# A change to a kernel

A Trainium2 kernel in Tile. Each change is traced through the code before it is run; then its result is given, and at the end why.

## The inputs

From the reference program:

~~~python
D_MODEL = 1024
BATCH = 1
SEQ = 512
DEPTH = 2
N_HEADS = 16
HEAD_DIM = D_MODEL // N_HEADS
D_FF = -(-8 * D_MODEL // (3 * 256)) * 256
N_A_LAYERS = DEPTH // 2
N_B_LAYERS = DEPTH - N_A_LAYERS
BLOCK = 128
ROPE_THETA = 10000.0
NORM_EPS = 1e-6
DILATED_BRANCHES = ((128, 1), (512, 4), (2048, 16))
DEPTH_2 = 1
HG_HEADS = 4
HG_KDIM = 128
HG_VDIM = 128
HG_KWIDTH = HG_HEADS * HG_KDIM
HG_WIDTH = HG_HEADS * HG_VDIM
DA_HEADS = 4
DA_HEAD_DIM = 64
DA_WIDTH = DA_HEADS * 2 * DA_HEAD_DIM
MIX_WIDTH = HG_WIDTH + DA_WIDTH
IN_SIZES = (HG_KWIDTH, HG_KWIDTH, HG_WIDTH, HG_WIDTH, DA_WIDTH, DA_WIDTH, DA_WIDTH)
IN_WIDTH = sum(IN_SIZES)
D_FF_2 = -(-8 * D_MODEL // (3 * 256)) * 256
CHUNK = 64
Q_BLOCK = 128
EPS = 1e-6
N_MOD = 6
_drawn_inputs = setup_inputs
def setup_inputs(seed=0):
    out = dict(first_inputs(seed))
    for name, value in second_inputs(seed + 1).items():
        if name != "x":
            out[name + "_2"] = value
    return out
def setup_inputs(seed=0):
    import zlib
    import numpy as np
    out = dict(_drawn_inputs(seed))
    spreads = {}
    factors = {'norm_mix': 3.272,
     'norm_kv': 8.0,
     'norm_ffn': 2.922,
     'norm_final': 2.708,
     'b_ada_2': 4.443,
     'norm1_w_2': 7.539,
     'hgrn_gnorm_w_2': 8.0,
     'diff_lambda_k1_2': 4.634,
     'diff_lambda_q2_2': 64.0,
     'diff_lambda_k2_2': 64.0,
     'diff_subln_w_2': 64.0,
     'norm2_w_2': 8.0,
     'final_norm_w_2': 7.678}
    for name, (base, spread) in spreads.items():
        noise = np.random.default_rng([zlib.crc32(name.encode()), seed]).standard_normal(out[name].shape)
        drawn = base * np.exp(spread * noise) if base else spread * noise
        out[name] = __import__('jax').numpy.asarray(drawn.astype(out[name].dtype))
    for name, factor in factors.items():
        out[name] = (out[name] * factor).astype(out[name].dtype)
    return out
~~~

## The kernel

This version passes the check below. Parts that the changes do not touch are left out, as marked.

~~~python
import math
from contextlib import ExitStack
import numpy as np
import concourse.bass as bass
import concourse.tile as tile
from concourse import mybir
from concourse._compat import with_exitstack
FT = mybir.dt.float32
FR = mybir.dt.float32r
U8 = mybir.dt.uint8
I32 = mybir.dt.int32
AF = mybir.ActivationFunctionType
OP = mybir.AluOpType
P = 128
T = 512
D = 1024
KT = 8
NTB = 4
FF = 2816
NF = FF // P
HALF = NF // 2
EPS = 1e-6
NEG = -1.0e30
UNIT = 16
LATE = 2
ORDER_IN = (("f", 0), ("va", 0), ("a", 0), ("f", 1), ("vh", 0), ("a", 1), ("va", 1), ("a", 2), ("f", 2), ("a", 3), ("f", 3),
            ("vh", 1), ("g", 0), ("g", 1), ("g", 2), ("g", 3))
ORDER2 = (4, 5, 0, 1, 6, 2, 7, 3)
LAT = 0.2
RAWBUFS = 2
QKBUFS = 2
VZBUFS = 2
AHEAD = 0.4
VEC = {}
_o = 0
for _n, _w in (("norm_mix0", 8), ("norm_mix1", 8), ("norm_kv", 8), ("norm_ffn0", 8), ("norm_ffn1", 8),
               ("norm_final", 8), ("norm1", 8), ("norm2", 8), ("final", 8), ("c", 8), ("b_ada", 48),
               ("gnorm", 1), ("subln", 1), ("lb", 8), ("lam", 256)):
    VEC[_n] = (_o, _w)
    _o += _w
NVEC = _o
CST = {"tri": 0, "nones": 1, "mask0": 2, "ident": 3}
def weight_plan():
    tiles = []
    gains = {}
    def gain(name, width, i0):
        for hu in range(i0 // 8, len(tiles) // 8):
            gains[hu] = (name, width)
    def form_a(name, m_list, nk=KT, k0=0, c0=0):
        for m in m_list:
            for k in range(nk):
                tiles.append((name, (k0 + k) * P, c0 + m * P))
    def form_b(name, c0):
        for k in range(KT):
            for j in range(4):
                tiles.append((name, k * P, c0 + j * P))
    def pair_k(name, ca, cb):
        for k in range(KT):
            for c in (ca, cb):
                tiles.append((name, k * P, c))
    def out_proj(name, order):
        for ks in (order[:KT - LATE], order[KT - LATE:]):
            for m in range(KT):
                for k in ks:
                    tiles.append((name, k * P, m * P))
    def ffn(g, u, d):
        for half in range(2):
            for f in range(half * HALF, (half + 1) * HALF):
                form_a(g, [f])
                form_a(u, [f])
            form_a(d, range(8), nk=HALF, k0=half * HALF)
    for p in range(8):
        if p:
            form_a("w_qkv_a", [p])
            form_a("w_qkv_a", [p], c0=D)
        else:
# ... lines 77 to 79 left out
    ffn("w_gate0", "w_up0", "w_down0")
    while len(tiles) % UNIT:
        tiles.append(None)
    for p in range(8):
        i = len(tiles)
# ... lines 85 to 92 left out
    for what, h in ORDER_IN:
        if what == "f":
            form_a("w_in_2", [h], c0=512)
            form_a("w_in_2", [h], c0=0)
        elif what == "a":
            form_a("w_in_2", [h], c0=2048)
            form_a("w_in_2", [h], c0=2560)
        elif what == "g":
            form_a("w_in_2", [h], c0=1536)
        else:
# ... lines 103 to 107 left out
PLAN, GAINS = weight_plan()
NTILES = len(PLAN)
NUNITS = -(-NTILES // UNIT)
LNEXP = "natural_log_exp_and_others"
SILU = "silu_and_others"
SIGMOID = "sigmoid_and_others"
TABLES = {AF.Exp: LNEXP, AF.Ln: LNEXP, AF.Silu: SILU, AF.Sigmoid: SIGMOID}
class Pool:
    def __init__(self, core, pool):
        self.core, self.pool, self.rings = core, pool, {}
    def tile(self, shape, dtype, name, bufs=1, tag=None):
        t = self.pool.tile(shape, dtype, name=name, tag=tag or name, bufs=bufs)
        ring = self.rings.setdefault(tag or name, [])
        ring.append(t.tensor.name)
        if len(ring) > bufs:
            self.core.inherit(t.tensor.name, ring[-1 - bufs])
        return t
class Core:
    def __init__(self, nc):
        self.nc = nc
        self.pe_t = 0.0
        self.act_t = 0.0
        self.dve_t = 0.0
        self.dma_t = 0.0
        self.flags = {}
        self.free = list(range(8))
        self.held = []
        self.threads = []
        self.spans = {}
        self.table = None
    def _span(self, ap):
        w = ap.ap[0][0]
        lo = ap.offset % w
        hi = lo + 1 + sum(s * (n - 1) for s, n in tuple(ap.ap)[1:])
        name = ap.tensor.name
        if ap.space == bass.MemoryType.PSUM:
            lo, hi = lo // 512 * 512, -(-hi // 512) * 512
        return name, lo, hi
    def inherit(self, name, old):
        t = [max(w, r) for _, _, w, r, _, _ in self.spans.pop(old, [])]
        if t:
            self.spans[name] = [(0, 1 << 30, 0.0, max(t), None, None)]
    def _ready(self, eng, outs, ins):
        t = 0.0
        for aps, write in ((outs, True), (ins, False)):
            for ap in aps:
                name, lo, hi = self._span(ap)
                psum = ap.space == bass.MemoryType.PSUM
                for a, b, w, r, we, re in self.spans.get(name, ()):
                    if a < hi and lo < b:
                        if we != eng:
                            t = max(t, w)
                        if (write or psum) and re != eng:
                            t = max(t, r)
        return t
    def _done(self, eng, outs, ins, t):
        for aps, write in ((ins, False), (outs, True)):
            for ap in aps:
                name, lo, hi = self._span(ap)
                kept = [e for e in self.spans.get(name, ()) if not (lo <= e[0] and e[1] <= hi and (write or e[4] is None
                                                                     and e[3] < t))]
                if not write:
                    kept = [e for e in kept if not (e[0] == lo and e[1] == hi and e[4] is None and e[5] == eng)]
                kept.append((lo, hi, t, 0.0, eng, None) if write else (lo, hi, 0.0, t, None, eng))
                self.spans[name] = kept
    def _run(self, eng, cost, outs, ins):
        t = max(getattr(self, eng), self._ready(eng, outs, ins)) + cost
        setattr(self, eng, t)
        self._done(eng, outs, ins, t + LAT)
        return t + LAT
    def mm(self, out, lhsT, rhs, start, stop, n=512, group=True):
        self.nc.tensor.matmul(out, lhsT, rhs, start=start, stop=stop, skip_group_check=not group)
        n = max(n, 16)
        cost = max(n / 600.0, 0.213) if rhs.dtype == FT else max(n / 2400.0, 0.105)
        return self._run("pe_t", cost + 0.003, [out], [lhsT, rhs])
    def tr(self, out, in_, ident):
        self.nc.tensor.transpose(out, in_, ident)
        return self._run("pe_t", 0.108, [out], [in_])
    def act(self, out, in_, func, n=512, **kw):
        need = TABLES.get(func)
        if need and need != self.table:
            self.preload(need)
        self.nc.scalar.activation(out, in_, func, **kw)
        aps = [kw[k] for k in ("scale", "bias") if k in kw and not isinstance(kw[k], float)]
        outs = [out] + ([kw["accum_out"]] if "accum_out" in kw else [])
        src = 0.05 if in_.space == bass.MemoryType.PSUM else 0.095
        return self._run("act_t", n / 1200.0 + src + (0.09 if aps else 0.0) + 0.09 * (len(outs) - 1), outs, [in_] + aps)
    def preload(self, name):
        if self.table == name:
            return
        self.table = name
        if name != SIGMOID:
            self.nc.scalar.preload_act_table_set(name)
        self.act_t = max(self.act_t, self.pe_t) + 1.28
    def _dve(self, n, rate, outs, ins):
        return self._run("dve_t", n / rate + 0.065 if n > 16 else 0.2, outs, ins)
    def tt(self, out, a, b, op, n=512):
        self.nc.vector.tensor_tensor(out, a, b, op)
        return self._dve(n, 960.0, [out], [a, b])
    def ts(self, out, a, s1, s2, op0, op1=None, n=512, fast=True):
        if op1 is None:
            self.nc.vector.tensor_scalar(out, a, s1, None, op0)
        else:
            self.nc.vector.tensor_scalar(out, a, s1, s2, op0, op1)
        aps = [x for x in (s1, s2) if x is not None and not isinstance(x, (int, float))]
        return self._dve(n + (125 if aps and n > 16 else 0), 1920.0 if fast else 960.0, [out], [a] + aps)
    def stt(self, out, a, s, b, op0, op1, n=512):
        self.nc.vector.scalar_tensor_tensor(out, a, s, b, op0, op1)
        return self._dve(n + (0 if isinstance(s, float) else 58), 960.0, [out],
                         [a, b] + ([] if isinstance(s, float) else [s]))
    def ttr(self, out, a, b, s, first, op0, op1, acc, n=512):
        self.nc.vector.tensor_tensor_reduce(out, a, b, s, first, op0, op1, acc)
        return self._dve(n, 960.0, [out, acc], [a, b])
    def where(self, out, mask, a, n=512):
        self.nc.vector.copy_predicated(out, mask, a)
        return self._dve(n, 960.0, [out], [a, mask, out])
    def recip(self, out, a):
        self.nc.vector.reciprocal(out, a)
        return self._dve(16, 960.0, [out], [a])
    def copy(self, out, a, n=512):
        self.nc.vector.tensor_copy(out, a)
        return self._dve(n, 960.0, [out], [a])
    def dma(self, out, a, kb, sbuf=False):
        self.nc.sync.dma_start(out, a)
        t = max(self.dma_t, self._ready("dma_t", [out], [a] if sbuf else []) + 1.4, self.pe_t + 1.4) + kb / 360.0
        self.dma_t = t
        self._done("dma_t", [out], [a] if sbuf else [], t + 1.6)
        return t + 1.6
    def now(self):
        return self.pe_t + LAT
    def there(self, *aps):
        t = self._ready("pe_t", (), aps)
        if t > self.pe_t:
            yield t
    def set(self, flag, t=0.0):
        self.flags[flag] = t
    def get(self, *flags):
        for f in flags:
            if f not in self.flags:
                yield f
        t = max(self.flags[f] for f in flags)
        if t > self.pe_t:
            yield t
    def alloc(self, n=1):
        if len(self.free) < n:
            yield lambda: len(self.free) >= n
        got, self.free = self.free[:n], self.free[n:]
        t = max((max(e[2], e[3]) for b in got for e in self.spans.get(self.psum, ()) if e[0] <= b * 512 < e[1]),
                default=0.0)
        if t > self.pe_t:
            yield t
        return got
    def reserve(self, banks):
        self.held = [b for b in banks if b not in self.free]
        self.free = [b for b in self.free if b not in banks]
    def release(self, banks):
        self.free += [b for b in banks if b not in self.held]
        self.held = [b for b in self.held if b not in banks]
    def spawn(self, gen, prio=10):
        th = [prio, len(self.threads), gen, None, 0.0]
        self.threads.append(th)
    def run(self, main):
        self.spawn(main, 1000)
        live = self.threads
        while live:
            ready = []
            for th in live:
                c = th[3]
                if c is None or (c in self.flags if isinstance(c, str) else c()):
                    ready.append(th)
            assert ready, ([(th[0], th[3]) for th in live], self.free)
            now = [th for th in ready if th[4] <= self.pe_t]
            if now:
                th = min(now, key=lambda q: (q[0], q[1]))
            else:
                th = min(ready, key=lambda q: q[4])
                self.pe_t = th[4]
            th[3], th[4] = None, 0.0
            try:
                r = next(th[2])
            except StopIteration:
                live.remove(th)
                continue
            if isinstance(r, (int, float)):
                th[4] = r
            else:
                th[3] = r
@with_exitstack
def kernel_body(ctx: ExitStack, tc, wst, wada, xT, vec, cst, rope, bias1, alibi, hmask, out):
    nc = tc.nc
    E = Core(nc)
    ctx.enter_context(tc.manual_schedule())
    persist = ctx.enter_context(tc.tile_pool(name="persist", bufs=1))
    wpool = Pool(E, ctx.enter_context(tc.tile_pool(name="wpool", bufs=1)))
    tmp = Pool(E, ctx.enter_context(tc.tile_pool(name="tmp", bufs=1)))
    psum = ctx.enter_context(tc.tile_pool(name="psum", bufs=1, space=bass.MemoryType.PSUM))
    ps = psum.tile([P, 8, 512], FT, name="ps")
    E.psum = ps.tensor.name
    h = persist.tile([P, KT, T], FT, name="h")
    xh = persist.tile([P, KT, T], FR, name="xh")
    xl = persist.tile([P, KT, T], FR, name="xl")
    vt = persist.tile([P, NVEC], FT, name="vt")
    ident = persist.tile([P, P], FT, name="ident")
    cr = persist.tile([P, 4, P], FR, name="cr")
    ones = persist.tile([P, 1], FT, name="ones")
    mod = persist.tile([P, 48], FT, name="mod")
    sc = persist.tile([P, KT], FT, name="sc")
    acc = persist.tile([P, T], FT, name="acc")
    acc2 = persist.tile([P, T], FT, name="acc2")
    rb = persist.tile([P, T], FT, name="rb")
    rc = persist.tile([P, 4, NTB], FT, name="rc")
    gv = persist.tile([P, 64], FT, name="gv")
    def V(name, k=0, n=1):
        o, _ = VEC[name]
        return vt[:, o + k:o + k + n]
    def C(name):
        return cr[:, CST[name], :]
    raw, half_hi, half_lo, pending = {}, {}, {}, {}
    state = {"loaded": 0, "prepped": 0, "i": 0}
    NHALF = -(-NTILES // 8)
    def load_unit(split=1):
        u = state["loaded"]
        t = wpool.tile([P, UNIT * P], FT, name="wraw", bufs=RAWBUFS)
        n = min(UNIT, NTILES - u * UNIT) * P
        s = n // split
        for i in range(split):
            E.dma(t[:, i * s:(i + 1) * s], wst[u, :, i * s:(i + 1) * s], s / 2)
        raw[u] = t
        state["loaded"] += 1
    def finish(hu):
        while pending[hu]:
            if pending[hu][0][0] > E.pe_t:
                yield pending[hu][0][0]
            else:
                lower(hu)
    def lower(hu):
        _, op, args, w = pending[hu].pop(0)
        op(*args, n=w)
    def prep_half(split=1):
        hu = state["prepped"]
        t0 = hu * 8
        u, b = divmod(hu, 2)
        n = min(8, NTILES - t0) * P
        src = raw[u][:, b * 1024:b * 1024 + n]
        hi = wpool.tile([P, 1024], FR, name="whi", bufs=3)
        lo = wpool.tile([P, 1024], FR, name="wlo", bufs=3)
        g = GAINS.get(hu)
        name, w = g or (None, n // split)
        todo = pending[hu] = []
        for i in range(n // w):
            c = slice(i * w, (i + 1) * w)
            if g:
                v = V(name, PLAN[t0 + i * (w // P)][1] // P)
                d = E.act(hi[:, c], src[:, c], AF.Copy, scale=v, n=w)
                todo.append((d, E.stt, (lo[:, c], src[:, c], v, hi[:, c].bitcast(FT), OP.mult, OP.subtract), w))
            else:
                d = E.act(hi[:, c], src[:, c], AF.Copy, n=w)
                todo.append((d, E.tt, (lo[:, c], src[:, c], hi[:, c].bitcast(FT), OP.subtract), w))
        E.spawn(finish(hu), 8)
        half_hi[hu], half_lo[hu] = hi, lo
        state["prepped"] += 1
    def wtile(i, n=1, look=2, top=NHALF - 1):
        hu = i // 8
        while state["prepped"] <= min(hu + look, top):
            while state["loaded"] <= min(state["prepped"] // 2 + RAWBUFS - 1, NUNITS - 1):
                load_unit()
            prep_half()
        while pending[hu]:
            lower(hu)
        o = (i % 8) * P
        return half_hi[hu][:, o:o + n * P], half_lo[hu][:, o:o + n * P]
    def take(n):
        i = state["i"]
        state["i"] += n
        return i
    def skip_to_unit():
        state["i"] = -(-state["i"] // UNIT) * UNIT
    HALVES = (slice(0, T // 2), slice(T // 2, T))
    FULL = slice(0, T)
    def xs(k):
        return xh[:, k, :], xl[:, k, :]
    def mm3(o, w, x, first, last, n=T):
        E.mm(o, w[0], x[0], first, False, n=n)
        E.mm(o, w[0], x[1], False, False, n=n)
        E.mm(o, w[1], x[0], False, last, n=n)
    def frees(flag):
        return lambda k: E.set(f"{flag}{k}", E.now())
    def gemm_a(bank, i0, x=xs, nk=KT, stride=1, look=2, top=NHALF - 1, cols=FULL, hook=None, need=None, ks=None):
        n = cols.stop - cols.start
        ks = ks or range(nk)
        for k in ks:
            if need:
                yield from E.get(f"{need}{k}")
            a, b = x(k)
            w = wtile(i0 + k * stride, look=look, top=top)
            yield from E.there(*w, a[:, cols], b[:, cols])
            mm3(ps[:, bank, cols], w, (a[:, cols], b[:, cols]), k == ks[0], k == ks[-1], n)
            if hook:
                hook(k)
            yield
    def gemm_two(banks, i0, hook=None, need=None, sk=1, sm=KT, halves=None):
        for t, cols in enumerate(halves or (FULL,)):
            for k in range(KT):
                if hook:
                    hook(k)
                if need:
                    yield from E.get(f"{need}{k}_{t}" if halves else f"{need}{k}")
                for y in range(2):
                    w = wtile(i0 + sk * k + sm * y, look=2 - y if sm > 1 else 2)
                    yield from E.there(*w, xh[:, k, cols], xl[:, k, cols])
                    mm3(ps[:, banks[y], cols], w, (xh[:, k, cols], xl[:, k, cols]), k == 0, k == KT - 1,
# ... lines 419 to 434 left out
    def split_hi(k, gain=None):
        if gain is None:
            return E.act(xh[:, k, :], h[:, k, :], AF.Copy)
        return E.act(xh[:, k, :], h[:, k, :], AF.Copy, scale=V(gain, k))
    def split_lo(k, gain=None):
        if gain is None:
            return E.tt(xl[:, k, :], h[:, k, :], xh[:, k, :].bitcast(FT), OP.subtract)
        return E.stt(xl[:, k, :], h[:, k, :], V(gain, k), xh[:, k, :].bitcast(FT), OP.mult, OP.subtract)
    def square(a, k, gain=None, c=FULL):
        n = c.stop - c.start
        if k == 0:
            q = a[:, c]
        elif n == T:
            q = tmp.tile([P, T], FT, name="sq", bufs=2)
        else:
            q = tmp.tile([P, n], FT, name="sqh", bufs=4)
        if gain is None:
            return q, E.act(q, h[:, k, c], AF.Square, n=n)
        return q, E.act(q, h[:, k, c], AF.Square, scale=V(gain, k), n=n)
    SPLIT = {"L2": KT - 2, "Z": KT - 2, "F2": 0}
    def update(m, bank, tag, x=True, gain=None, scale=None, gain2=None, after=None, t=None):
        c = FULL if t is None else HALVES[t]
        n = c.stop - c.start
        if scale is None:
            d = E.tt(h[:, m, c], ps[:, bank, c], h[:, m, c], OP.add, n=n)
        else:
            d = E.stt(h[:, m, c], ps[:, bank, c], scale(m), h[:, m, c], OP.mult, OP.add, n=n)
        E.release([bank])
        if tag is None:
            return
        yield d
        if x and after is None:
            d1 = split_hi(m, gain)
            yield d1
            d1 = split_lo(m, gain)
            E.set(f"{tag}x{m}", d1)
        if m:
            yield from E.get(f"{tag}a{m - 1}" + (f"_{t}" if t is not None and m > SPLIT[tag] else ""))
        q, d = square(acc, m, c=c)
        if gain2:
            q2, d2 = square(acc2, m, gain2, c)
        yield d
        if m:
            d = E.tt(acc[:, c], acc[:, c], q, OP.add, n=n)
        if gain2:
            yield d2
            if m:
                d = E.tt(acc2[:, c], acc2[:, c], q2, OP.add, n=n)
        E.set(f"{tag}a{m}" + ("" if t is None else f"_{t}"), d)
        if x and after is not None:
            yield from E.get(f"{after}{m}")
            d1 = split_hi(m, gain)
# ... lines 487 to 489 left out
    ALL = tuple(range(NTB))
    BLOCKS = ((0, 1), (2, 3))
    def col_sums(src, bank, tbs=ALL, c0=0):
        for tb in tbs:
            E.mm(ps[:, bank, c0 + tb:c0 + tb + 1], src[:, tb * P:(tb + 1) * P], ones, True, True, n=16)
    def rsqrt_cols(dst, m, n=NTB):
        t = tmp.tile([P, 3, n], FT, name="rs", bufs=4)
        yield E.act(t[:, 0], m, AF.Ln, n=4)
        yield E.act(t[:, 1], t[:, 0], AF.Exp, scale=-0.5, n=4)
        E.tt(t[:, 2], t[:, 1], t[:, 1], OP.mult, n=4)
        E.tt(t[:, 2], t[:, 2], m, OP.mult, n=4)
        E.ts(t[:, 2], t[:, 2], -0.5, 1.5, OP.mult, OP.add, n=4)
        yield E.tt(dst, t[:, 1], t[:, 2], OP.mult, n=4)
    def rstd_cols(dst, src, bank, width, tbs=ALL):
        col_sums(src, bank, tbs)
        yield E.now()
        n = len(tbs)
        m = tmp.tile([P, n], FT, name="ms", bufs=4)
        yield E.ts(m, ps[:, bank, tbs[0]:tbs[0] + n], 1.0 / width, EPS, OP.mult, OP.add, n=4)
        yield from rsqrt_cols(dst, m, n)
    def bcast(src, bank, tbs=ALL):
        for i, tb in enumerate(tbs):
            E.tr(ps[:, bank, tb * P:(tb + 1) * P], src[:, i:i + 1].to_broadcast([P, P]), ident)
    def norm(tag, cols, banks=None, table=None, gate=None):
        yield from E.get(f"{tag}a{KT - 1}")
        if gate:
            yield from E.get(gate)
        b = banks or (yield from E.alloc())
        preload()
        yield from rstd_cols(rc[:, 0], acc, b[0], D)
        if table:
            preload(table)
        E.set(cols, E.pe_t)
        bcast(rc[:, 0], b[0])
        yield E.now()
        E.set(f"{tag}rb", E.act(rb, ps[:, b[0], :], AF.Copy))
        if banks is None:
            E.release(b)
    def preload(name=LNEXP):
        E.preload(name)
    KEYS = (((1, 0), (3, 384)), ((2, 0),), ((0, 0),))
    QRYS = (((2, 0), (0, 384)), ((1, 0),), ((3, 0),))
    GW = (512, 256, 512)
    KPOS = {j: (g, c0) for g, bl in enumerate(KEYS) for j, c0 in bl}
    ZB = ((0, 1), (2,), (3, 4))
    def zv(g, hd, c0, c1):
        if g == 1:
            return ps[:, 2, hd * 256 + c0:hd * 256 + c1]
        return ps[:, ZB[g][hd], c0:c1]
    def zview(g):
        if g == 1:
            return ps[:, 2, :].rearrange("p (hd n) -> p hd n", hd=2)
        return ps[:, ZB[g][0]:ZB[g][0] + 2, :]
    def make_pad(pool):
        t = pool.tile([P, 2, 2, P], FR, name="pad")
        nc.gpsimd.memset(t.bitcast(FT), 0.0)
        return t
    def fill_pad(pad, hi, lo, c0):
        for i, a in enumerate((hi, lo)):
            for hd in range(2):
                r = slice(hd * 64, hd * 64 + 64)
                if i:
                    d = E.copy(pad[r, i, hd, :], a[r, c0:c0 + P], n=P)
                else:
                    E.act(pad[r, i, hd, :], a[r, c0:c0 + P], AF.Copy, n=P)
        return d
    PASSES = ((0, 0), (0, 1), (1, 0))
    def out_operand(tag, o, flags, xfree, order=tuple(range(KT))):
        def add_k(k):
            yield from E.get(*flags[k], f"{xfree}{k}")
            yield E.act(xh[:, k, :], o[:, k, :], AF.Copy)
            E.set(f"{tag}k{k}", E.tt(xl[:, k, :], o[:, k, :], xh[:, k, :].bitcast(FT), OP.subtract))
        for k in order:
            E.spawn(add_k(k), 5)
    def out_proj(tag, upd, order=tuple(range(KT)), scale=None, halves=None):
        def partial(m, b):
            yield E.now()
            if scale is None:
                E.tt(h[:, m, :], ps[:, b, :], h[:, m, :], OP.add)
            else:
                E.stt(h[:, m, :], ps[:, b, :], scale(m), h[:, m, :], OP.mult, OP.add)
            E.release([b])
        early, late = order[:KT - LATE], order[KT - LATE:]
# ... lines 573 to 584 left out
        i += KT * len(early)
        for t, cols in enumerate(halves or (FULL,)):
            n = cols.stop - cols.start
            for m0 in range(0, KT, 4):
# ... lines 589 to 602 left out
    def ffn(tag, pool, explicit, upd, split=False):
        ph = [pool.tile([P, T], FR, name=f"ph{i}") for i in range(HALF)]
        pl = [pool.tile([P, T], FR, name=f"pl{i}") for i in range(HALF)]
        def act_chain(half, f, bg, bu):
            if half:
                yield from E.get(f"{tag}d{f}")
            s = pool.tile([P, T], FT, name="fs", bufs=2)
# ... lines 610 to 612 left out
            else:
                yield from E.get(f"{tag}rb")
                g = pool.tile([P, T], FT, name="fg", bufs=2)
                u = pool.tile([P, T], FT, name="fu", bufs=2)
# ... lines 617 to 622 left out
            yield d
            yield E.act(ph[f], s, AF.Copy)
            E.set(f"{tag}p{half}_{f}", E.tt(pl[f], s, ph[f].bitcast(FT), OP.subtract))
        for half in range(2):
            for f in range(HALF):
# ... lines 628 to 645 left out
                for m in range(last, KT):
                    b = yield from E.alloc()
                    yield from gemm_a(b[0], i + (m - last) * HALF, lambda k: (ph[k], pl[k]), nk=HALF, cols=HALVES[t],
                                      top=NHALF - 1 if t else (i + (KT - last) * HALF - 1) // 8)
                    E.spawn(upd(m, b[0], half, t), 3)
    E.dma(h[:, 0, :], xT[:, 0, :], 256)
    load_unit(split=4)
    E.dma(vt, vec, 200)
    E.dma(h[:, 1, :], xT[:, 1, :], 256)
    craw = tmp.tile([P, 4, P], FT, name="craw", tag="sq", bufs=2)
    E.dma(craw, cst, 256)
    E.dma(h[:, 2, :], xT[:, 2, :], 256)
    load_unit()
    for k in range(3, KT):
        E.dma(h[:, k, :], xT[:, k, :], 256)
    nc.vector.memset(ones, 1.0)
    preload()
    def evac_v(tag, pool, p, bank, vz, keep=False):
        yield from E.get(f"{tag}0rb")
        f = pool.tile([P, T], FT, name="vT", bufs=2)
        d = E.tt(f, ps[:, bank, :], rb, OP.mult)
        E.release([] if keep else [bank])
        if keep:
            E.set("Az1_-1", d)
        yield d
        if p >= VZBUFS:
            yield from E.get(f"{tag}pv{p - VZBUFS}")
        b = yield from E.alloc()
        for j in range(NTB):
            E.tr(ps[:, b[0], j * P:(j + 1) * P], f[:, j * P:(j + 1) * P], ident)
        yield E.now()
        t = vz[p] = pool.tile([P, NTB, 4, 64], FR, name="vz", bufs=VZBUFS)
        z = ps[:, b[0], :].rearrange("p (j hd e) -> p j hd e", j=NTB, hd=2)
        hi = t[:, :, 0:4:3, :]
        yield E.act(hi, z, AF.Copy)
        d = E.tt(t[:, :, 1:3, :], z, hi.bitcast(FT), OP.subtract)
        E.release(b)
        E.set(f"{tag}v{p}", d)
    def pv(tag, pool, p, w, vz, o):
        def evac(hd, bank):
            yield E.now()
            r, x = slice(hd * 64, hd * 64 + 64), slice(64 - hd * 64, 128 - hd * 64)
            t = pool.tile([P, T], FT, name="pvt")
            yield E.act(t[r, :], ps[x, bank, :], AF.Copy)
            d = E.tt(o[r, p, :], ps[r, bank, :], t[r, :], OP.add)
            E.release([bank])
            E.set(f"{tag}o{p}_{hd}", d)
        yield from E.get(f"{tag}w0_{p}", f"{tag}v{p}")
        for hd in range(2):
            b = yield from E.alloc()
            for x, j in enumerate((1, 3, 2, 0)):
                g, c0 = KPOS[j]
                yield from E.get(f"{tag}w{g}_{p}", f"{tag}v{p}")
                n = T - P * j
                for y in range(2):
                    E.mm(ps[:, b[0], j * P:], vz[p][:, j, 2 * hd:2 * hd + 2, :].rearrange("p x e -> p (x e)"),
                         w[g][y][:, hd, c0:c0 + n], not x and not y, True, n=n, group=False)
            if hd:
                E.set(f"{tag}pv{p}", E.now())
            E.spawn(evac(hd, b[0]), 4)
    def attention0(pool):
        o = pool.tile([P, KT, T], FT, name="o")
        vz, pad = {}, make_pad(pool)
        qk = {}
        def evac_qk(p, which, bank, scale, keep=False):
            yield from E.get("A0rb")
            f = pool.tile([P, T], FT, name="qkf", bufs=2)
            d = E.stt(f, ps[:, bank, :], scale, rb, OP.mult, OP.mult)
            E.release([] if keep else [bank])
            if keep:
                E.set("Az2_-1", d)
            yield d
            if p >= QKBUFS:
                yield from E.get(f"Aqk{p - QKBUFS}")
            hi = pool.tile([P, T], FR, name=which + "hi", bufs=QKBUFS)
            lo = pool.tile([P, T], FR, name=which + "lo", bufs=QKBUFS)
            qk[which, p] = (hi, lo)
            yield E.act(hi, f, AF.Copy)
            d = E.tt(lo, f, hi.bitcast(FT), OP.subtract)
            if which == "k":
                yield d
                if p:
                    yield from E.get(f"Aqk{p - 1}")
                d = fill_pad(pad, hi, lo, 2 * P)
            E.set(f"A{which}{p}", d)
        def first_hook(k):
            if k == 0:
                for kk in range(2):
                    split_hi(kk, "norm_mix0")
                    E.set(f"A0x{kk}", split_lo(kk, "norm_mix0"))
                E.act(cr, craw, AF.Copy)
                E.copy(ident, craw[:, 3, :], n=P)
            if k + 2 < KT:
# ... lines 739 to 741 left out
            if k:
                d = E.tt(acc, acc, q, OP.add)
            E.set(f"A0a{k}", d)
        def pair(p):
# ... lines 746 to 748 left out
            def chain(g):
# ... lines 750 to 752 left out
                t = e[g] = pool.tile([P, 2, GW[g]], FT, name=f"e{g}")
                yield E.ts(t.bitcast(I32), z[g].bitcast(I32), 0x7FFFFFFF, None, OP.bitwise_and, n=n, fast=False)
                yield E.act(t, t, AF.Exp, scale=-1.0, n=n)
                yield E.act(t, t, AF.Ln, bias=1.0, n=n)
                yield E.stt(t, z[g], 0.0, t, OP.max, OP.add, n=n)
                if p:
                    yield from E.get(f"Asp{g}_{p - 1}")
                hi = pool.tile([P, 2, GW[g]], FR, name=f"sph{g}")
                lo = pool.tile([P, 2, GW[g]], FR, name=f"spl{g}")
                sp[g] = (hi, lo)
                yield E.act(hi, t, AF.Copy, n=n)
                E.set(f"As{g}_{p}", E.tt(lo, t, hi.bitcast(FT), OP.subtract, n=n))
            def weights(g):
                n = 2 * GW[g]
# ... lines 767 to 774 left out
                hi = pool.tile([P, 2, GW[g]], FR, name=("wh0", "wh1", "sph2")[g])
                lo = pool.tile([P, 2, GW[g]], FR, name=("wl0", "wl1", "spl2")[g])
                w[g] = (hi, lo)
                yield E.act(hi, e[g], AF.Copy, n=n)
                d = E.tt(lo, e[g], hi.bitcast(FT), OP.subtract, n=n)
                E.set(f"Ae{g}_{p}")
                E.set(f"Aw{g}_{p}", d)
            def suffix(j):
                g, c0 = KPOS[j]
                for hd in range(2):
                    for j2 in range(3, j - 1, -1):
                        g2, c2 = KPOS[j2]
                        n = T - P * j2
                        for i in range(2):
                            E.mm(zv(g, hd, c0 + P * (j2 - j), c0 + T - P * j),
                                 C("tri") if j2 == j else C("nones"), sp[g2][i][:, hd, c2:c2 + n],
                                 False, True, n=n, group=False)
            yield from E.get(f"Aq{p}", f"Ak{p}")
            q, kk = qk["q", p], qk["k", p]
            for g, blocks in enumerate(KEYS):
                yield from E.get(f"Az{g}_{p - 1}")
                for a, b in PASSES:
                    for j, c0 in blocks:
                        for hd in range(2):
# ... lines 799 to 801 left out
                            if g == 1:
                                st, mv, first = pad[:, a, hd, :], q[b][:, j * P:], first and not hd
                            E.mm(zv(g, hd, c0, c0 + T - P * j), st, mv, first, False, n=T - P * j, group=False)
                for j, c0 in blocks:
# ... lines 806 to 822 left out
            E.set(f"Asp2_{p}", E.now())
        state["i"] = 0
        prep_half(split=2)
        E.reserve(range(5))
# ... lines 827 to 829 left out
        for p in range(8):
            if p == 0:
# ... lines 832 to 835 left out
                E.spawn(pair(p), 10 + p)
            for which, scale in (("q", 0.125), ("k", 1.0))[:2 * (p > 0)]:
                if p >= QKBUFS:
                    yield from E.get(f"Aqk{p - QKBUFS}")
                early = (p, which) == (1, "q")
                b = (3,) if early else (yield from E.alloc())
                yield from gemm_a(b[0], take(KT))
                E.spawn(evac_qk(p, which, b[0], scale, early), 4)
                if which == "k":
                    E.spawn(pair(p), 10 + p)
# ... lines 846 to 848 left out
            yield from gemm_a(b[0], take(KT), hook=frees("Ax") if p == 7 else None)
            E.spawn(evac_v("A", pool, p, b[0], vz, not p), 4)
        yield from out_proj("O0", lambda m, b, t: update(m, b, "F0", gain="norm_ffn0", after="O0r"))
    def ada(pool):
        tiles = []
        def load():
            i = len(tiles)
            if i < 6 * KT:
                wt = pool.tile([P, D], FT, name="adaw", bufs=4)
                E.dma(wt, wada[i // KT, i % KT], 512)
                tiles.append(wt)
        yield from E.get("F0rb")
        for _ in range(3):
            load()
        yield E.pe_t + 15.0
        yield E.act(sc, V("c", 0, KT), AF.Silu, n=8)
        for j in range(6):
            a = pool.tile([P, D], FT, name="adacc", bufs=2)
            for k in range(KT):
# ... lines 868 to 870 left out
                else:
                    d = E.stt(a, tiles[i], sc[:, k:k + 1], a, OP.mult, OP.add, n=D)
                load()
                yield max(E.pe_t + 4.0, d)
            b = yield from E.alloc(2)
            for y in range(2):
                E.mm(ps[0:1, b[y], :], ones, a[:, y * 512:(y + 1) * 512], True, True)
            yield E.now()
            row = pool.tile([1, D], FT, name="adar", bufs=2)
            for y in range(2):
                d = E.act(row[:, y * 512:(y + 1) * 512], ps[0:1, b[y], :], AF.Copy)
                E.release([b[y]])
            r8 = pool.tile([KT, P], FT, name="ada8", bufs=2)
# ... lines 884 to 886 left out
            yield E.now()
            E.tt(mod[:, j * 8:j * 8 + 8], ps[:, b[0], 0:8], V("b_ada", j * 8, 8), OP.add, n=8)
            E.release(b)
        E.set("mod", E.now())
    X0 = (0, 4, 6)
    def softmax_rows(s, g, z, bias, mx, den):
        d = 0.0
        c = X0[g]
        for i, c0 in QRYS[g]:
            n = P * (i + 1)
            for hd in range(2):
                d = E.ttr(s[:, hd, c0:c0 + n], z(hd, c0, c0 + n), bias[:, T - n:], 1.0, 2 * NEG, OP.add,
                          OP.max, mx[:, c:c + 1], n=n)
                c += 1
# ... lines 901 to 913 left out
    def attention1(pool):
        o = pool.tile([P, KT, T], FT, name="o")
        vz, pad = {}, make_pad(pool)
        bias = pool.tile([P, T], FT, name="bias")
        rp = pool.tile([P, 2, T], FT, name="rp")
# ... lines 919 to 921 left out
        def evac_qk(p, which, bank, scale, x):
# ... lines 923 to 925 left out
            f = pool.tile([P, T], FT, name="rf", bufs=2)
            fs = pool.tile([P, T], FT, name="rfs", bufs=2)
            t1 = pool.tile([P, T], FT, name="rt", bufs=2)
# ... lines 929 to 939 left out
            hi = pool.tile([P, T], FR, name=which + "hi", bufs=2)
            lo = pool.tile([P, T], FR, name=which + "lo", bufs=2)
# ... lines 942 to 951 left out
        def rope_scale():
            yield from E.get("B0rb")
            for i in range(2):
                d = E.tt(rp[:, i, :], rp[:, i, :], rb, OP.mult)
            E.set("Brope", d)
        def pair(p):
            last = p == 7
            mx = pool.tile([P, 8], FT, name="mx", bufs=2)
            den = pool.tile([P, 8], FT, name="den", bufs=2)
            s, w = [None] * 3, [None] * 3
            def rows(g):
                s[g] = pool.tile([P, 2, GW[g]], FT, name=f"s{g}")
# ... lines 964 to 975 left out
            def weights(g):
# ... lines 977 to 981 left out
                hi = pool.tile([P, 2, GW[g]], FR, name=f"wh{g}")
                lo = pool.tile([P, 2, GW[g]], FR, name=f"wl{g}")
# ... lines 984 to 1050 left out
    def explicit_x(bank, gain, shift, tag, t):
        c = HALVES[t]
        n = T // 2
        for k in range(KT):
            u = tmp.tile([P, n], FT, name="ut", bufs=3)
            yield E.tt(u, ps[:, bank, c], h[:, k, c], OP.mult, n=n)
            E.act(u, u, AF.Identity, scale=gain(k), bias=shift(k), n=n)
            yield E.act(xh[:, k, c], u, AF.Copy, n=n)
            E.set(f"{tag}x{k}_{t}", E.tt(xl[:, k, c], u, xh[:, k, c].bitcast(FT), OP.subtract, n=n))
    def mod_col(j):
        return lambda k: mod[:, j * 8 + k:j * 8 + k + 1]
    ga, gb = gv[:, 0:8], gv[:, 8:16]
    def modulation():
        yield from E.get("mod")
        for g, j, names in ((ga, 8, ("norm1", "norm_final")), (gb, 32, ("norm2",))):
            E.ts(g, mod[:, j:j + 8], 1.0, None, OP.add, n=8)
            for n in names:
                d = E.tt(g, g, V(n, 0, 8), OP.mult, n=8)
        E.set("mods", d)
    def norm_in(t):
# ... lines 1071 to 1079 left out
        m = tmp.tile([P, 2, 2], FT, name="mi", bufs=4)
        e = tmp.tile([P, 2], FT, name="me", bufs=4)
# ... lines 1082 to 1084 left out
        rr = tmp.tile([P, 2, 2], FT, name="ri", bufs=4)
# ... lines 1086 to 1092 left out
    def residual_in():
        yield from E.get("L2n0", "L2n1")
        b = yield from E.alloc()
        bcast(rc[:, 0], b[0])
        yield E.now()
        yield E.act(rb, ps[:, b[0], :], AF.Copy)
        E.release(b)
        for k in range(KT):
            E.stt(h[:, k, :], h[:, k, :], V("norm_final", k), rb, OP.mult, OP.mult)
            yield E.dve_t + 1.0
        E.set("L2h", E.dve_t)
    def norm_half(tag, t, bank):
        tbs = BLOCKS[t]
        yield from E.get(f"{tag}a{KT - 1}_{t}")
        b = yield from E.alloc(2)
        bank += b
        if t == 0:
            preload()
        r = tmp.tile([P, 2], FT, name="rh", bufs=4)
        yield from rstd_cols(r, acc, b[0], D, tbs)
        bcast(r, b[1], tbs)
        yield E.now()
    def norm_mid(tag, t, gain, shift):
        b = []
        yield from norm_half(tag, t, b)
        yield from explicit_x(b[1], gain, shift, tag, t)
        if t:
            preload(SILU)
        E.release(b)
    def head_norm(pool, bank, width, gain, dst):
        yield E.now()
        q = pool.tile([P, T], FT, name="hsq", bufs=2)
        d = E.act(q, ps[:, bank, :], AF.Square)
        yield d
        E.act(dst, ps[:, bank, :], AF.Copy)
        c = tmp.tile([P, NTB], FT, name="hc", bufs=4)
        yield from rstd_cols(c, q, bank, width)
        bcast(c, bank)
        yield E.now()
        yield E.stt(dst, dst, gain, ps[:, bank, :], OP.mult, OP.mult)
    def layer2(pool):
        o = pool.tile([P, KT, T], FT, name="o")
        vh = pool.tile([P, NTB, 512], FT, name="vh")
        va = pool.tile([P, NTB, 512], FT, name="va")
        hm = pool.tile([P, 7, P], U8, name="hm")
        hmf = pool.tile([P, 7, P], FT, name="hmf", tag="at", bufs=2)
# ... lines 1139 to 1141 left out
        def setup():
# ... lines 1143 to 1149 left out
            lp = pool.tile([P, 2, 64], FT, name="lp")
# ... lines 1151 to 1162 left out
        def evac_f(hd, bank):
            yield from E.get("Csetup")
            if hd >= 2:
                yield from E.get(f"Chgo{hd - 2}")
            f = pool.tile([P, T], FT, name="hf", bufs=2)
            k = pool.tile([P, T], FT, name="hk", bufs=2)
            fq[hd] = [f, k]
            yield E.act(f, ps[:, bank, :], AF.Sigmoid)
            E.release([bank])
            yield E.ts(f, f, om[:, hd:hd + 1], lb[:, hd:hd + 1], OP.mult, OP.add)
            E.set(f"Cf{hd}", E.ts(k, f, -1.0, 1.0, OP.mult, OP.add))
        def evac_q(hd, bank):
            if hd >= 2:
                yield from E.get(f"Chgo{hd - 2}")
            q = pool.tile([P, T], FT, name="hq", bufs=2)
            fq["q", hd] = q
            E.set(f"Chq{hd}", E.act(q, ps[:, bank, :], AF.Copy))
            E.release([bank])
        def evac_a(hd, which, bank):
            if hd >= 1:
                yield from E.get(f"Cqk{hd - 1}")
            hi = pool.tile([P, T], FR, name=which + "hi")
            lo = pool.tile([P, T], FR, name=which + "lo")
            qk[which, hd] = (hi, lo)
            scale = 0.125 if which == "q" else 1.0
            yield E.act(hi, ps[:, bank, :], AF.Copy, scale=scale)
            d = E.stt(lo, ps[:, bank, :], scale, hi.bitcast(FT), OP.mult, OP.subtract)
            E.release([bank])
            E.set(f"C{which}{hd}", d)
        def evac_g(hd, bank):
            yield from E.get(f"Chgo{hd}")
            sg = pool.tile([P, T], FT, name="sg", tag="hf", bufs=2)
            yield E.act(sg, ps[:, bank, :], AF.Silu)
            E.release([bank])
            E.set(f"Co{hd}", E.tt(o[:, hd, :], o[:, hd, :], sg, OP.mult))
        def vcols(dst, half, flag):
# ... lines 1199 to 1210 left out
            def evac():
                yield E.now()
                for y in range(2):
                    d = E.act(dst[:, 2 * y:2 * y + 2, half * 256:half * 256 + 256],
                              ps[:, b[y], :].rearrange("p (a b) -> p a b", a=2), AF.Copy)
                    E.release([b[y]])
                    yield d
                E.set(f"{flag}{half}", d)
            E.spawn(evac(), 4)
        def one(evac, *args, **kw):
            b = yield from E.alloc()
            yield from gemm_a(b[0], take(KT), **kw)
            E.spawn(evac(*args, b[0]), 4)
        def hgrn(heads):
            for hd in heads:
# ... lines 1226 to 1228 left out
                at = pool.tile([P, 10, P], FT, name="at", bufs=2)
                a4 = at[:, 0:4, :]
                def blocks(b):
                    for t4 in range(4):
                        c = slice(t4 * P, (t4 + 1) * P)
                        E.mm(ps[:, b, c], k[:, c], q[:, c], True, True, n=P)
# ... lines 1235 to 1287 left out
        AB = (0, 2, 0)
        TB = (0, 2, 1)
        biases = []
        def load_bias(hd):
            biases.append(pool.tile([P, T], FT, name="al", bufs=2))
            E.dma(biases[-1], alibi[hd], 256)
        def attn():
            yield lambda: not E.held
            load_bias(0)
            for hd in range(4):
# ... lines 1298 to 1301 left out
                avh = pool.tile([P, NTB, P], FR, name="avh")
                avl = pool.tile([P, NTB, P], FR, name="avl")
# ... lines 1304 to 1308 left out
                mx = pool.tile([P, 8], FT, name="mx")
                den = pool.tile([P, 8], FT, name="den")
                s, w = [None] * 3, [None] * 3
                def rows(g):
                    s[g] = pool.tile([P, 2, GW[g]], FT, name=f"s{g}")
# ... lines 1314 to 1326 left out
                def weights(g):
                    n = GW[g]
                    yield E.now()
                    z = ps[:, TB[g], 0:n]
                    hi = pool.tile([P, n], FR, name=f"wh{g}")
                    lo = pool.tile([P, n], FR, name=f"wl{g}")
                    w[g] = (hi, lo)
                    yield E.act(hi, z, AF.Copy, n=n)
                    E.set(f"Cw{g}_{hd}", E.tt(lo, z, hi.bitcast(FT), OP.subtract, n=n))
# ... lines 1336 to 1393 left out
    def final(t):
        c = HALVES[t]
        b = []
        yield from norm_half("Z", t, b)
        for k in range(KT):
            E.stt(h[:, k, c], h[:, k, c], V("final", k), ps[:, b[1], c], OP.mult, OP.mult, n=T // 2)
            E.dma(out[:, k, c], h[:, k, c], 128, sbuf=True)
            yield E.dve_t
    def down(nxt, **kw):
        def upd(m, b, half, t=None):
            return update(m, b, nxt if half else None, scale=kw.get("scale"), x=kw.get("x", True),
                          gain2=kw.get("gain2"), t=t)
        return upd
    def main():
        with tc.tile_pool(name="attn0", bufs=1) as pool:
            pool = Pool(E, pool)
            yield from attention0(pool)
        with tc.tile_pool(name="ffn0", bufs=1) as pool:
# ... lines 1412 to 1418 left out
        with tc.tile_pool(name="attn1", bufs=1) as pool:
            pool = Pool(E, pool)
            yield from attention1(pool)
        with tc.tile_pool(name="ffn1", bufs=1) as pool:
# ... lines 1423 to 1428 left out
        with tc.tile_pool(name="layer2", bufs=1) as pool:
# ... lines 1430 to 1433 left out
        with tc.tile_pool(name="ffn2", bufs=1) as pool:
# ... lines 1435 to 1439 left out
def _cols(a):
    return np.ascontiguousarray(a.reshape(-1, P).T)
# ... lines 1442 to 1455 left out
    mult = (dist <= 128).astype(int) + (dist % 4 == 0) + (dist % 16 == 0)
# ... lines 1457 to 1491 left out
_ORDER = ("wst", "wada", "xT", "vec", "cst", "rope", "bias1", "alibi", "hmask")
def kernel(**inputs):
# ... lines 1494 to 1497 left out
    args = [nc.dram_tensor(n, arrays[n].shape, mybir.dt.from_np(arrays[n].dtype), kind="ExternalInput").ap()
            for n in _ORDER]
    out = nc.dram_tensor("out", (P, KT, T), FT, kind="ExternalOutput").ap()
# ... lines 1501 to 1506 left out
~~~

## The check

Each version is built for the chip and then run in the instruction-level simulator with its race detector on. The run must end, and the outputs must be finite and agree with the reference within bounds. A version can fail by a data race, a semaphore race, a deadlock, NaN or inf, wrong values, a read of memory that it has not written, or a refusal by the build. The simulator fills memory that was never written with NaN and refuses most reads of bytes that still belong to an earlier tile. Tile gives a tile its slot at its first write; tiles of one tag take their slots in the order in which the code first writes them, while other ready work may be reordered; a deadlock over slots is found when the kernel is built. The race detector takes semaphore waits and drains, with what follows from them, as order. Queue order serves between TensorE's matmuls and transposes, except in the row-tile case below; on another engine it does not order a compute instruction's write after an earlier compute instruction's read, whatever the distance. It also counts as data races, when nothing orders them, two engines on one PSUM bank and 32-partition quadrant, reads included; two matmuls from different row tiles of one tiling mode into one bank and quadrant; and two Pool instructions in which different Q7 cores both read or both write the same 16 partitions, the cores being counted from each operand's start partition. A wait on an engine's compute instruction covers its earlier compute instructions. Most reads of SBUF or PSUM bytes last written under another tensor's name are refused, padding included.

## Change 1, to the kernel above

~~~diff
--- before.py
+++ after.py
@@ -31,6 +31,8 @@
 QKBUFS = 2
 VZBUFS = 2
 AHEAD = 0.4
+SLACK = 0.3
+FORCE = 3
 VEC = {}
 _o = 0
 for _n, _w in (("norm_mix0", 8), ("norm_mix1", 8), ("norm_kv", 8), ("norm_ffn0", 8), ("norm_ffn1", 8),
@@ -322,7 +324,7 @@
         return vt[:, o + k:o + k + n]
     def C(name):
         return cr[:, CST[name], :]
-    raw, half_hi, half_lo, pending = {}, {}, {}, {}
+    raw, half_hi, half_lo, highs, lows = {}, {}, {}, {}, {}
     state = {"loaded": 0, "prepped": 0, "i": 0}
     NHALF = -(-NTILES // 8)
     def load_unit(split=1):
@@ -334,15 +336,36 @@
             E.dma(t[:, i * s:(i + 1) * s], wst[u, :, i * s:(i + 1) * s], s / 2)
         raw[u] = t
         state["loaded"] += 1
+    def raise_(hu):
+        out, a, w, v, op, args = highs[hu].pop(0)
+        d = E.act(out, a, AF.Copy, n=w) if v is None else E.act(out, a, AF.Copy, scale=v, n=w)
+        lows[hu].append((d, op, args, w))
+    def lower(hu):
+        _, op, args, w = lows[hu].pop(0)
+        op(*args, n=w)
     def finish(hu):
-        while pending[hu]:
-            if pending[hu][0][0] > E.pe_t:
-                yield pending[hu][0][0]
+        hs, ls = highs[hu], lows[hu]
+        while hs or ls:
+            th = max(E.act_t - SLACK, E._ready("act_t", [hs[0][0]], [hs[0][1]])) if hs else 1e9
+            tl = max(E.dve_t - SLACK, ls[0][0]) if ls else 1e9
+            if min(th, tl) > E.pe_t:
+                yield min(th, tl)
+            elif th <= E.pe_t:
+                raise_(hu)
             else:
                 lower(hu)
-    def lower(hu):
-        _, op, args, w = pending[hu].pop(0)
-        op(*args, n=w)
+        load_ahead()
+    def flush(hu):
+        while highs.get(hu):
+            raise_(hu)
+        while lows.get(hu):
+            lower(hu)
+    def load_ahead():
+        while state["loaded"] < NUNITS:
+            old = 2 * (state["loaded"] - RAWBUFS)
+            if any(x >= state["prepped"] or highs[x] or lows[x] for x in range(max(old, 0), old + 2)):
+                break
+            load_unit()
     def prep_half(split=1):
         hu = state["prepped"]
         t0 = hu * 8
@@ -353,27 +376,33 @@
         lo = wpool.tile([P, 1024], FR, name="wlo", bufs=3)
         g = GAINS.get(hu)
         name, w = g or (None, n // split)
-        todo = pending[hu] = []
+        todo, lows[hu] = [], []
+        highs[hu] = todo
         for i in range(n // w):
             c = slice(i * w, (i + 1) * w)
             if g:
                 v = V(name, PLAN[t0 + i * (w // P)][1] // P)
-                d = E.act(hi[:, c], src[:, c], AF.Copy, scale=v, n=w)
-                todo.append((d, E.stt, (lo[:, c], src[:, c], v, hi[:, c].bitcast(FT), OP.mult, OP.subtract), w))
+                todo.append((hi[:, c], src[:, c], w, v, E.stt,
+                             (lo[:, c], src[:, c], v, hi[:, c].bitcast(FT), OP.mult, OP.subtract)))
             else:
-                d = E.act(hi[:, c], src[:, c], AF.Copy, n=w)
-                todo.append((d, E.tt, (lo[:, c], src[:, c], hi[:, c].bitcast(FT), OP.subtract), w))
-        E.spawn(finish(hu), 8)
+                todo.append((hi[:, c], src[:, c], w, None, E.tt,
+                             (lo[:, c], src[:, c], hi[:, c].bitcast(FT), OP.subtract)))
+        E.spawn(finish(hu), 900)
         half_hi[hu], half_lo[hu] = hi, lo
         state["prepped"] += 1
     def wtile(i, n=1, look=2, top=NHALF - 1):
         hu = i // 8
         while state["prepped"] <= min(hu + look, top):
-            while state["loaded"] <= min(state["prepped"] // 2 + RAWBUFS - 1, NUNITS - 1):
-                load_unit()
+            if state["prepped"] // 2 not in raw:
+                for x in range(state["prepped"]):
+                    flush(x)
+                load_ahead()
             prep_half()
-        while pending[hu]:
-            lower(hu)
+        if highs[hu] or lows[hu]:
+            flush(hu)
+            load_ahead()
+        if i % 8 >= FORCE:
+            flush(hu + 1)
         o = (i % 8) * P
         return half_hi[hu][:, o:o + n * P], half_lo[hu][:, o:o + n * P]
     def take(n):
@@ -685,9 +714,8 @@
         def evac(hd, bank):
             yield E.now()
             r, x = slice(hd * 64, hd * 64 + 64), slice(64 - hd * 64, 128 - hd * 64)
-            t = pool.tile([P, T], FT, name="pvt")
-            yield E.act(t[r, :], ps[x, bank, :], AF.Copy)
-            d = E.tt(o[r, p, :], ps[r, bank, :], t[r, :], OP.add)
+            yield E.act(o[r, p, :], ps[x, bank, :], AF.Copy)
+            d = E.tt(o[r, p, :], ps[r, bank, :], o[r, p, :], OP.add)
             E.release([bank])
             E.set(f"{tag}o{p}_{hd}", d)
         yield from E.get(f"{tag}w0_{p}", f"{tag}v{p}")
~~~

### Trace

**Step 1. The diff in order.**
- Adds `SLACK = 0.3` and `FORCE = 3`.
- Replaces `pending` with `highs` and `lows`. `raise_` issues the ScalarE copy raw→`whi`, and `lower` issues the VectorE residual into `wlo`.
- `finish` now issues both kinds. `flush` drains a half at once, and `load_ahead` issues raw DMAs (tag `wraw`, 2 slots).
- `prep_half` creates the `whi`/`wlo` tiles (3 slots each) and only records the work. The thread priority goes from 8 to 900.
- `wtile` has new load, flush and force logic.
- `pv.evac` drops tile `pvt`. ScalarE writes `o[r, p, :]` and VectorE adds in place.

**Step 2. Is every byte of a half written before a matmul reads it?** Matmul operands come through `wtile`. It runs `if highs[hu] or lows[hu]: flush(hu)` before returning slices. `flush` empties `highs` first (each `raise_` appends to `lows`), then `lows`. A half holds one 1024-wide piece, two of 512 at `split=2`, or gain-width pieces, and all are drained. The key exists because the loop prepares up to `min(hu + look, top)`, the same bound as before. `flush(hu + 1)` uses `.get`, so an unprepared half costs nothing. No matmul can precede its weights.

**Step 3. `finish`, by branches.** With `hs` full and `ls` empty, `tl = 1e9`, so either a time is yielded or `raise_` runs. With `hs` empty, `th = 1e9`, so the `else` branch needs `tl <= pe_t`, which implies `ls` is nonempty. If a flush empties both during a yield, `while hs or ls` ends, because both names alias the same list objects. `todo` is filled in `prep_half` before the spawn. `_ready` uses only the AP's offset, pattern, name and space, so asking before the first write is harmless. The pop from an empty list does not occur.

**Step 4. Raw slots.** At the start two `load_unit` calls give `loaded = 2`. `load_ahead` for unit 2 has `old = 0` and tests halves 0 and 1: both must be prepared with empty lists. All reads of `raw[0]` are then issued before unit 2's DMA takes that slot. In the middle, for unit 50, the halves are 96 and 97. For `loaded` below 2 the range is empty and never reads a missing key. At the end `loaded < NUNITS` stops it.

Can `prep_half` find no `raw[u]`? If `prepped // 2 not in raw`, then `prepped = 2u` and `loaded = u`. All halves below `2u` are flushed, so the test on `2u-4` and `2u-3` passes and unit u loads. Unit u+1 follows, testing `2u-2` and `2u-1`, also flushed. The DMA waits only on work issued earlier, so the SP queue cannot close a cycle.

**Step 5. `whi`/`wlo` slots, now taken at a deferred first write.** The danger: a half whose first write comes so late that three later halves hold the slots, which wait for matmuls still to be issued. Plain `gemm_a` at half h: preparing h+2 happens at the first `wtile` of h, after the last matmul of h-1 was issued. The unreleased halves are then h, h+1 and h+2, which makes three. If the thread for h+2 raises before that for h+1, it takes the slot of h-2 or h-1, and the other slot remains. The swap is harmless. When h+3 is prepared at half h+1, h is finished and `flush(h+1)` has run or runs before the matmul. Still three unreleased at most.

**Step 6. Revisited halves.** The printed second part of `ffn` walks the same tiles for both column halves with `top = (i + (KT - last) * HALF - 1) // 8` on the first pass. The first pass thus prepares nothing past the last half it needs, and `flush` of an unprepared half does nothing. On the second pass a new half is prepared only after the last use of the half three before it. `gemm_two` with `sm=KT` uses h and h+1 with `look=2 - y`, so the top is h+2 on both passes. `FORCE` flushes at most h+2, whose slot comes from h-1, already finished. Three slots suffice.

**Step 7. Could a half be skipped and written too late?** `skip_to_unit` could jump over padding. Projections 8·3·64 = 1536, the output projection 64, and the FFN 22·16 + 8·22 = 528 give 2128 = 133·16, so the first padding loop adds nothing. The plan for the second layer is partly left out. Even there, `flush(hu + 1)` at position 3 or later covers the following half. Unit changes also flush every prepared half.

**Step 8. Ordering of the split itself.** Each `lower` reads raw and `hi.bitcast(FT)` and writes `lo`. Its `raise_` is always issued before it, and Tile's tracked dependency puts the wait between ScalarE and VectorE. The values are the former ones: the same scale `v`, `OP.mult`, `OP.subtract`. `AF.Copy` is not in `TABLES`, so moved copies force no table switch. A gain column lies in `vt`, whose DMA is issued before `main` runs.

**Step 9. Threads left at the end.** `run` loops until `live` is empty and `finish` always yields times, so the last halves drain. `wpool` belongs to the outer context and outlives the layer pools. No pool is closed under them.

**Step 10. `pv.evac`.** For hd 0, r = 0:64 and x = 64:128. ScalarE copies PSUM partitions 64–127 to `o[0:64, p, :]`, the same partition shift as with `t`. VectorE then reads `ps[r]` and `o[r]` and writes `o[r]`. That is one PSUM and one SBUF input, so the Trainium skill's limit of one PSUM tensor input on VectorE holds, and the pair of SBUF inputs in different quadrants does not arise.

Is in-place safe? Output and input patterns are identical, fp32, in an element-by-element op. `tensor_tensor` has no two-port mode by the skill page "VectorE: DVE Perf Modes", so the split-half overlap trouble is absent.

Does anything need the old `o[r, p, :]`? The old code also overwrote it wholly, and the flag `{tag}o{p}_{hd}` is set only after the add. The two reads of the bank, ScalarE then VectorE, touch one bank but are ordered by the write-then-read of `o`. The hd 1 pair uses partitions 64–127 of `o`, disjoint bytes. Removing `pvt` removes only a scratch slot.

**Step 11. Lines left out.** `out_proj`, `gemm_b`, `vcols`, and parts of `attention0` and `ffn` call `wtile` out of sight, so their `look` values cannot be checked. The preparation bound they rely on is unchanged.

**Step 12. Weighing.** The riskiest new access is the late first write of a `whi` tile against three slots. It is closed by `flush(hu)` together with the unchanged bound `min(hu + look, top)`. Raw reuse is closed by the `highs[x] or lows[x]` test in `load_ahead`. The in-place add keeps its order and its values. The forecast is a pass, with the remaining doubt on slot order in the unseen callers.

Verdict before the run: it passes the check (chance of passing: 86 in 100).

### Result

The version passed the check.

## Why change 1 passed

A near version deadlocked:

~~~text
DeadlockException: Deadlock detected!
Tile pvt_6023 (needed by I-6024, InstActivation from kernel.py::192) is waiting for a slot of tag 'pvt' (without tag= or offset=, a tile's tag is its name) of pool 'attn1' (bufs=1); all of that tag's slots are held by pvt_6021.
If the tiles on a line above must be live at the same time, raise bufs= for their tag or give some of them another tag.
  line 1530, in kernel: with tile.TileContext(nc) as tc:
~~~

From that version to this one:

~~~diff
--- before.py
+++ after.py
@@ -715,7 +715,6 @@
             yield E.now()
             r, x = slice(hd * 64, hd * 64 + 64), slice(64 - hd * 64, 128 - hd * 64)
-            t = pool.tile([P, T], FT, name="pvt")
-            yield E.act(t[r, :], ps[x, bank, :], AF.Copy)
-            d = E.tt(o[r, p, :], ps[r, bank, :], t[r, :], OP.add)
+            yield E.act(o[r, p, :], ps[x, bank, :], AF.Copy)
+            d = E.tt(o[r, p, :], ps[r, bank, :], o[r, p, :], OP.add)
             E.release([bank])
             E.set(f"{tag}o{p}_{hd}", d)
~~~

The weakest place is `evac` in `pv`, which runs as a separate thread for each `hd`. The near version took `t = pool.tile([P, T], FT, name="pvt")`, one slot, wrote it with `E.act`, and yielded before issuing the `E.tt` that reads it. If the second thread issues its activation inside that gap, its tile needs a slot whose last reader stands later in the issued order. The message shows this: pvt_6023, needed by I-6024 (InstActivation), waits on the only slot, held by pvt_6021. The close numbers make it likely that no add was issued between the two activations.

The kernel before the change also had one `pvt` slot. There, likely, only the modelled times made each add come before the next activation. Moving the weight copies into `finish` and `flush` changed those times.

This version has no such tile. Each thread writes and adds in `o[r, p, :]`, inside the long-lived tile `o`, and `hd` picks disjoint 64-partition halves. Either thread may run first. Within a thread the tracked write and read of `o` order the ScalarE copy before the VectorE add. The deciding rule: all slots of a tag held by a tile not yet released, as in the message, is a deadlock when that tile's last read itself waits for the write that needs the slot or for work held up behind that write.

On a chip. No chip run of this version is shown, and a pass in the simulator leaves that open.

The trace in hindsight. The forecast was right, but the decisive step 10 closed the in-place add and missed the slot wait. Its "Removing `pvt` removes only a scratch slot" is false: it also removes the wait that deadlocked the near version.

Step 7 is false at "8·3·64 = 1536". One projection of one pair is 8 tiles, so 8·3·8 = 192, and with 64 and 528 the sum is 784 = 49·16. There is still no padding, if the unprinted lines hold what is assumed. Also false there is "Unit changes also flush every prepared half": that happens only when `state["prepped"] // 2 not in raw`.

Step 12 ranked `whi` slots as riskiest. Steps 7 and 11 rested on left-out lines. The pass settles the doubt about unseen callers' `whi`/`wlo` slots for this build.

To carry over. When a change shifts the modelled times that interleave generator threads, check every one-slot tile whose write and last read are separated by a `yield`, and whether a second thread can write the same tag in between.
